# Overlapping the start of attention with the end of the gated delta rule for blocks 1 to 3: unit order, split key and value loads, and the semaphores around them

A Trainium2 kernel in raw Bass, reviewed for correctness before it was run.

## The reference

~~~python
import math
import jax, jax.numpy as jnp
from jax import lax
import numpy as np
D_MODEL = 1024
BATCH = 1
SEQ = 1024
DEPTH = 1
CHUNK = 64
GDN_HEADS = 4
GDN_DK = 128
GDN_DV = 128
GDN_QK = GDN_HEADS * GDN_DK
GDN_VW = GDN_HEADS * GDN_DV
CONV_K = 4
FX_HEADS = 8
FX_DH = 64
FX_W = FX_HEADS * FX_DH
Q_BLOCK = 128
PEER_HEADS = 8
PEER_NKEYS = 128
PEER_DKEY = 256
PEER_TOPK = 16
PEER_NEXPERTS = PEER_NKEYS * PEER_NKEYS
PEER_TOKEN_BLOCK = 128
DEEPNORM_ALPHA = (2.0 * DEPTH) ** 0.25
DEEPNORM_BETA = (8.0 * DEPTH) ** -0.25
IN_SIZES = (GDN_QK, GDN_QK, GDN_VW, GDN_VW, GDN_HEADS, GDN_HEADS, FX_W, FX_W, FX_W, FX_HEADS, D_MODEL, D_MODEL)
IN_WIDTH = sum(IN_SIZES)
IN_VALUE_SEGMENTS = (2, 8)
kernel_name = 'hybrid_gdn_fox_peer_deepnorm'
def _layernorm(x, g, b, eps=1e-5):
    xf = x.astype(jnp.float32)
    mu = jnp.mean(xf, axis=-1, keepdims=True)
    var = jnp.mean(jnp.square(xf - mu), axis=-1, keepdims=True)
    y = (xf - mu) * lax.rsqrt(var + eps) * g.astype(jnp.float32) + b.astype(jnp.float32)
    return y.astype(x.dtype)
def _l2norm(x, eps=1e-6):
    return x * lax.rsqrt(jnp.sum(jnp.square(x), axis=-1, keepdims=True) + eps)
def _causal_depthwise_conv(x, w):
    kw, c = w.shape
    return lax.conv_general_dilated(x, w[:, None, :].astype(x.dtype), window_strides=(1,), padding=[(kw - 1, 0)], dimension_numbers=('NWC', 'WIO', 'NWC'), feature_group_count=c)
def _gated_delta_rule(q, k, v, g, beta):
    b, h, s, dk = q.shape
    dv = v.shape[-1]
    n = s // CHUNK
    q = q.reshape(b, h, n, CHUNK, dk)
    k = k.reshape(b, h, n, CHUNK, dk)
    v = v.reshape(b, h, n, CHUNK, dv)
    g = g.reshape(b, h, n, CHUNK)
    beta = beta.reshape(b, h, n, CHUNK)
    gc = jnp.cumsum(g, axis=-1)
    tril = jnp.tril(jnp.ones((CHUNK, CHUNK), bool))
    strict = jnp.tril(jnp.ones((CHUNK, CHUNK), bool), -1)
    diff = gc[..., :, None] - gc[..., None, :]
    decay = jnp.where(tril, jnp.exp(jnp.where(tril, diff, 0.0)), 0.0)
    kb = k * beta[..., None]
    m = jnp.where(strict, jnp.einsum('bhnid,bhnjd->bhnij', kb, k) * decay, 0.0)
    a = m + jnp.eye(CHUNK, dtype=m.dtype)
    rhs = jnp.concatenate([v * beta[..., None], kb * jnp.exp(gc)[..., None]], axis=-1)
    sol = lax.linalg.triangular_solve(a, rhs, left_side=True, lower=True)
    u, w = sol[..., :dv], sol[..., dv:]
    qk = jnp.einsum('bhnid,bhnjd->bhnij', q, k) * decay
    qg = q * jnp.exp(gc)[..., None]
    glast = gc[..., -1]
    kd = k * jnp.exp(glast[..., None] - gc)[..., None]
    def step(state, inp):
        u_n, w_n, qk_n, qg_n, kd_n, gl_n = inp
        v_new = u_n - jnp.einsum('bhcd,bhde->bhce', w_n, state)
        o = jnp.einsum('bhcd,bhde->bhce', qg_n, state) + jnp.einsum('bhij,bhje->bhie', qk_n, v_new)
        state = state * jnp.exp(gl_n)[..., None, None] + jnp.einsum('bhcd,bhce->bhde', kd_n, v_new)
        return state, o
    xs = (jnp.moveaxis(u, 2, 0), jnp.moveaxis(w, 2, 0), jnp.moveaxis(qk, 2, 0), jnp.moveaxis(qg, 2, 0), jnp.moveaxis(kd, 2, 0), jnp.moveaxis(glast, 2, 0))
    s0 = jnp.zeros((b, h, dk, dv), jnp.float32)
    _, o = lax.scan(step, s0, xs)
    return jnp.moveaxis(o, 0, 2).reshape(b, h, s, dv)
def _gdn_branch(gq, gk, gv, gz, ga, gb, conv_w, a_log, dt_bias, norm_w, w_out):
    f32 = jnp.float32
    b, s, _ = gq.shape
    qkv = jax.nn.silu(_causal_depthwise_conv(jnp.concatenate([gq, gk, gv], axis=-1), conv_w))
    q, k, v = jnp.split(qkv, [GDN_QK, 2 * GDN_QK], axis=-1)
    q = _l2norm(q.reshape(b, s, GDN_HEADS, GDN_DK).transpose(0, 2, 1, 3).astype(f32)) * (GDN_DK ** -0.5)
    k = _l2norm(k.reshape(b, s, GDN_HEADS, GDN_DK).transpose(0, 2, 1, 3).astype(f32))
    v = v.reshape(b, s, GDN_HEADS, GDN_DV).transpose(0, 2, 1, 3).astype(f32)
    g = -jnp.exp(a_log.astype(f32)) * jax.nn.softplus(ga.astype(f32) + dt_bias.astype(f32))
    beta = jax.nn.sigmoid(gb.astype(f32))
    o = _gated_delta_rule(q, k, v, g.transpose(0, 2, 1), beta.transpose(0, 2, 1))
    o = o.transpose(0, 2, 1, 3)
    o = o * lax.rsqrt(jnp.mean(jnp.square(o), axis=-1, keepdims=True) + 1e-6) * norm_w.astype(f32)
    z = gz.reshape(b, s, GDN_HEADS, GDN_DV).astype(f32)
    o = (o * jax.nn.silu(z)).reshape(b, s, GDN_VW).astype(gq.dtype)
    return o @ w_out
def _forgetting_attention(q, k, v, log_f):
    s_len = q.shape[1]
    scale = FX_DH ** -0.5
    c = jnp.cumsum(log_f, axis=1).transpose(0, 2, 1)
    outs = []
    for i in range(s_len // Q_BLOCK):
        lo, hi = i * Q_BLOCK, (i + 1) * Q_BLOCK
        sc = jnp.einsum('bqhd,bkhd->bhqk', q[:, lo:hi], k[:, :hi]).astype(jnp.float32) * scale
        sc = sc + c[:, :, lo:hi, None] - c[:, :, None, :hi]
        causal = (lo + jnp.arange(Q_BLOCK))[:, None] >= jnp.arange(hi)[None, :]
        sc = jnp.where(causal, sc, -1e30)
        p = jax.nn.softmax(sc, axis=-1)
        outs.append(jnp.einsum('bhqk,bkhd->bqhd', p.astype(v.dtype), v[:, :hi]))
    return jnp.concatenate(outs, axis=1)
def _fox_branch(fq, fk, fv, ff, f_bias, w_out):
    b, s, _ = fq.shape
    q = fq.reshape(b, s, FX_HEADS, FX_DH)
    k = fk.reshape(b, s, FX_HEADS, FX_DH)
    v = fv.reshape(b, s, FX_HEADS, FX_DH)
    log_f = jax.nn.log_sigmoid(ff.astype(jnp.float32) + f_bias.astype(jnp.float32))
    o = _forgetting_attention(q, k, v, log_f).reshape(b, s, FX_W)
    return o @ w_out
def _peer(h, wq, keys, u_tab, v_tab):
    b, s, d = h.shape
    t = b * s
    hf = h.reshape(t, d)
    q = (hf @ wq).reshape(t, PEER_HEADS, 2, PEER_DKEY // 2)
    scores = jnp.einsum('thpd,hpnd->thpn', q, keys).astype(jnp.float32)
    top_s, top_i = lax.top_k(scores, PEER_TOPK)
    cand = top_s[:, :, 0, :, None] + top_s[:, :, 1, None, :]
    cand_idx = top_i[:, :, 0, :, None] * PEER_NKEYS + top_i[:, :, 1, None, :]
    best_s, best_pos = lax.top_k(cand.reshape(t, PEER_HEADS, PEER_TOPK * PEER_TOPK), PEER_TOPK)
    expert = jnp.take_along_axis(cand_idx.reshape(t, PEER_HEADS, PEER_TOPK * PEER_TOPK), best_pos, axis=-1)
    gate = jax.nn.softmax(best_s, axis=-1).astype(h.dtype)
    nb = t // PEER_TOKEN_BLOCK
    hk = PEER_HEADS * PEER_TOPK
    expert = expert.reshape(nb, PEER_TOKEN_BLOCK, hk)
    gate = gate.reshape(nb, PEER_TOKEN_BLOCK, hk)
    hb = hf.reshape(nb, PEER_TOKEN_BLOCK, d)
    def block(args):
        h_blk, e_blk, g_blk = args
        u = jnp.take(u_tab, e_blk, axis=0)
        act = jax.nn.gelu(jnp.einsum('td,tkd->tk', h_blk, u), approximate=False) * g_blk
        vv = jnp.take(v_tab, e_blk, axis=0)
        return jnp.einsum('tk,tkd->td', act, vv)
    y = lax.map(block, (hb, expert, gate))
    return y.reshape(b, s, d)
def _layer(h, w_in, gdn_conv_w, gdn_a_log, gdn_dt_bias, gdn_norm_w, fox_f_bias, w_out_gdn, w_out_fox, w_o, ln1_g, ln1_b, peer_wq, peer_keys, peer_u, peer_v, ln2_g, ln2_b):
    proj = h @ w_in
    splits = np.cumsum(IN_SIZES)[:-1].tolist()
    gq, gk, gv, gz, ga, gb, fq, fk, fv, ff, gate_a, gate_b = jnp.split(proj, splits, axis=-1)
    y_a = _gdn_branch(gq, gk, gv, gz, ga, gb, gdn_conv_w, gdn_a_log, gdn_dt_bias, gdn_norm_w, w_out_gdn)
    y_b = _fox_branch(fq, fk, fv, ff, fox_f_bias, w_out_fox)
    mix = jax.nn.sigmoid(gate_a) * y_a + jax.nn.sigmoid(gate_b) * y_b
    h = _layernorm(DEEPNORM_ALPHA * h + mix @ w_o, ln1_g, ln1_b)
    h = _layernorm(DEEPNORM_ALPHA * h + _peer(h, peer_wq, peer_keys, peer_u, peer_v), ln2_g, ln2_b)
    return h
def setup_inputs(seed: int = 0) -> dict:
    key = jax.random.key(seed)
    ks = jax.random.split(key, 20)
    f32 = jnp.float32
    L = DEPTH
    beta = DEEPNORM_BETA
    col_scale = np.ones((IN_WIDTH,), np.float32)
    off = np.cumsum((0,) + IN_SIZES)
    for seg in IN_VALUE_SEGMENTS:
        col_scale[off[seg]:off[seg + 1]] = beta
    nrm = jax.random.normal
    x = nrm(ks[0], (BATCH, SEQ, D_MODEL), f32)
    w_in = nrm(ks[1], (L, D_MODEL, IN_WIDTH), f32) * (D_MODEL ** -0.5) * jnp.asarray(col_scale)
    gdn_conv_w = nrm(ks[2], (L, CONV_K, 2 * GDN_QK + GDN_VW), f32) * (CONV_K ** -0.5)
    gdn_a_log = jnp.log(jax.random.uniform(ks[3], (L, GDN_HEADS), f32, 1.0, 16.0))
    dt = jnp.exp(jax.random.uniform(ks[4], (L, GDN_HEADS), f32, math.log(1e-3), math.log(1e-1)))
    gdn_dt_bias = dt + jnp.log(-jnp.expm1(-dt))
    gdn_norm_w = 1.0 + 0.02 * nrm(ks[5], (L, GDN_DV), f32)
    fox_f_bias = 2.0 + 0.1 * nrm(ks[6], (L, FX_HEADS), f32)
    w_out_gdn = nrm(ks[7], (L, GDN_VW, D_MODEL), f32) * (GDN_VW ** -0.5) * beta
    w_out_fox = nrm(ks[8], (L, FX_W, D_MODEL), f32) * (FX_W ** -0.5) * beta
    w_o = nrm(ks[9], (L, D_MODEL, D_MODEL), f32) * (D_MODEL ** -0.5) * beta
    ln1_g = 1.0 + 0.02 * nrm(ks[10], (L, D_MODEL), f32)
    ln1_b = 0.02 * nrm(ks[11], (L, D_MODEL), f32)
    peer_wq = nrm(ks[12], (L, D_MODEL, PEER_HEADS * PEER_DKEY), f32) * (D_MODEL ** -0.5)
    peer_keys = nrm(ks[13], (L, PEER_HEADS, 2, PEER_NKEYS, PEER_DKEY // 2), f32) * ((PEER_DKEY // 2) ** -0.5)
    peer_u = nrm(ks[14], (L, PEER_NEXPERTS, D_MODEL), f32) * (D_MODEL ** -0.5)
    peer_v = nrm(ks[15], (L, PEER_NEXPERTS, D_MODEL), f32) * beta
    ln2_g = 1.0 + 0.02 * nrm(ks[16], (L, D_MODEL), f32)
    ln2_b = 0.02 * nrm(ks[17], (L, D_MODEL), f32)
    return {'x': x, 'w_in': w_in, 'gdn_conv_w': gdn_conv_w, 'gdn_a_log': gdn_a_log, 'gdn_dt_bias': gdn_dt_bias, 'gdn_norm_w': gdn_norm_w, 'fox_f_bias': fox_f_bias, 'w_out_gdn': w_out_gdn, 'w_out_fox': w_out_fox, 'w_o': w_o, 'ln1_g': ln1_g, 'ln1_b': ln1_b, 'peer_wq': peer_wq, 'peer_keys': peer_keys, 'peer_u': peer_u, 'peer_v': peer_v, 'ln2_g': ln2_g, 'ln2_b': ln2_b}
def reference(x, w_in, gdn_conv_w, gdn_a_log, gdn_dt_bias, gdn_norm_w, fox_f_bias, w_out_gdn, w_out_fox, w_o, ln1_g, ln1_b, peer_wq, peer_keys, peer_u, peer_v, ln2_g, ln2_b):
    h = x
    for l in range(DEPTH):
        h = _layer(h, w_in[l], gdn_conv_w[l], gdn_a_log[l], gdn_dt_bias[l], gdn_norm_w[l], fox_f_bias[l], w_out_gdn[l], w_out_fox[l], w_o[l], ln1_g[l], ln1_b[l], peer_wq[l], peer_keys[l], peer_u[l], peer_v[l], ln2_g[l], ln2_b[l])
    return h
_drawn_inputs = setup_inputs
def setup_inputs(seed=0):
    import zlib
    import numpy as np
    out = dict(_drawn_inputs(seed))
    spreads = {}
    factors = {'gdn_norm_w': 4.391, 'fox_f_bias': 35.928, 'ln2_g': 8.16, 'ln2_b': 8.214}
    for name, (base, spread) in spreads.items():
        noise = np.random.default_rng([zlib.crc32(name.encode()), seed]).standard_normal(out[name].shape)
        drawn = base * np.exp(spread * noise) if base else spread * noise
        out[name] = __import__('jax').numpy.asarray(drawn.astype(out[name].dtype))
    for name, factor in factors.items():
        out[name] = (out[name] * factor).astype(out[name].dtype)
    return out
~~~

## The kernel before

This version passed the check below.

Parts that the change does not touch are left out, as marked.

~~~python
import concourse.bass as bass
from concourse import mybir
from contextlib import ExitStack
F32 = mybir.dt.float32
U32 = mybir.dt.uint32
ALU = mybir.AluOpType
ACT = mybir.ActivationFunctionType
AX = mybir.AxisListType
D = 1024
SEQ = 1024
P = 128
KB = D // P
T = 256
NB = SEQ // T
TT = T // P
NT = SEQ // P
GH = 4
FH = 8
FD = 64
PH = 8
TOPK = 16
SEL = PH * TOPK
ALPHA = 2.0 ** 0.25
NEG = -3.0e38
ROWS = 96
BETA0, FOX0 = 32, 64
LEVELS = 6
MA = (FH // 2) * 2 * TT
ARENA = 16134
NR = 18
NX = 9
NU, NQ = 16, 8
PHASE = 4
LAG = 8
SECOND, VSECOND = 160, 64
NCAND = 2 * TOPK // 2 + (TOPK - 1) * TOPK // 2
PROJECT = ([("sm", 0), ("sv", 0)] + [("conv", c) for c in range(13)] + [("z", 0), ("z", 1), ("rT", 0)]
           + [("fqk", c) for c in range(8)] + [("fv", 0), ("fv", 1)])
DELTA = [u for c in range(TT) for u in
         ([] if c else [("nrm", 0)]) + [("prod", c)] + [v for l in range(LEVELS) for v in [("lev", LEVELS * c + l)] + ([("og", c - 1)] if c and l == 1 else [])]
         + [("wu", c), ("ws", c), ("o", c)]] + [("og", TT - 1)]
ATTEND = [u for m in range(MA + 1) for u in (("att", m), ("ato", m))] + [("ot", 0)]
MERGE = [("mix", i) for i in range(8)] + [("wo", i) for i in range(2 * TT)] + [("ln", tt) for tt in range(TT)]
PASSES = [[u for i in range(PH * k, PH * k + PH) for u in (("top", 2 * i), ("top", 2 * i + 1), ("cand", i), ("sel", i))] + [("idx", k)]
          for k in range(TT)]
CHOOSE = [u for i in range(PH) for u in (("top", 2 * i), ("top", 2 * i + 1), ("cand", i), ("sel", i))] + [("idx", 0)]
def order():
# ... lines 48 to 54 left out
        units.append((kind, 0, i))
        upto = (n + 1) * len(beside) // (len(DELTA) - 1)
        here, done = beside[done:upto], upto
        if (kind, i) in gates:
            m = 2 * gates.index((kind, i))
            half = (len(here) + 1) // 2
            here = here[:half] + [("gt", m)] + here[half:] + [("gt", m + 1)]
        units += [(k, 0, j) for k, j in here]
    units += [(kind, 0, i) for kind, i in ATTEND[-1:] + MERGE]
    for b in range(NB):
        if b:
            late, done = PASSES[1][:-1] if b == 1 else [], 0
            for n, (kind, i) in enumerate(DELTA):
                units.append((kind, b, i))
                upto = min(len(late), max(0, n - 1) * len(late) // (len(DELTA) - 4))
                units += [(k, 0, j) for k, j in late[done:upto]]
                done = max(done, upto)
            assert done == len(late)
            units += [("idx", 0, 1)] if b == 1 else []
            units += [(kind, b, i) for kind, i in ATTEND + MERGE]
        after = PROJECT if b + 1 < NB else []
        done = 0
        choose = CHOOSE if b else PASSES[0]
        for n, (kind, i) in enumerate(choose):
            units.append((kind, b, i))
            upto = min(len(after), max(0, (n - 1) * len(after) // (len(choose) - 4)))
            units += [(k, b + 1, j) for k, j in after[done:upto]]
            done = max(done, upto)
        assert done == len(after)
    return units
UNITS = order()
SHARE = {"sm": 1.0, "sv": 7.0, "nrm": 6.0, "conv": 3.5, "z": 5.0, "rT": 1.5, "fqk": 3.5, "fv": 5.0, "prod": 12.0, "lev": 5.0, "wu": 4.0,
# ... lines 87 to 164 left out
DOTS, TOKS, DOTTED, BEGUN, SUMMED, FETCH, UPOS, VPOS = pace()
U_AT, V_AT = {p: k for k, p in enumerate(UPOS)}, {p: k for k, p in enumerate(VPOS)}
# ... lines 167 to 180 left out
WEIGHED = [s - 1 for s in BEGUN]
SLOT, BEFORE, WIDE = slots()
PLACED = UNITS.index(("idx", NB - 1, 0)) + 1
PITEMS = ([("sm", 0)] + [("qkv", c) for c in range(12)] + [("z", q) for q in range(4)]
# ... lines 185 to 204 left out
LOADS = item_loads()
# ... lines 206 to 211 left out
def build(nc, x, xT, w_qkv, w_z, w_sm, w_fqk, w_fv, w_mix, w_out, w_pq, conv_w, bias96, alog96,
          norm_w, ln, eu, ev, out):
    ctx = ExitStack()
    with ctx:
        def sb(name, shape, dt=F32):
            return ctx.enter_context(nc.sbuf_tensor(name, shape, dt))
        def sem(name):
            return ctx.enter_context(nc.semaphore(name))
        def sems(name, n=2):
            return [sem(f"{name}{i}") for i in range(n)]
        def dram(name, *shape):
            return nc.dram_tensor(name, list(shape), F32, kind="Internal").ap()
        banks = ctx.enter_context(nc.psum_tensor("banks", [P, 8 * 512], F32))
        B = [banks[:, 512 * i:512 * (i + 1)] for i in range(8)]
        BY = B[6:8]
# ... lines 227 to 318 left out
        PICK = [(tv0, ti0, tf0, cand0, bv0, bi0, gsum0, pos0, fab0, top10, eq0)] + [
            (tv, ti, tf, cand, bv, bi, gsum, pos, fab, top1, eq)] * (NB - 1)
        EIDF = [eidf[:, 0:1, :], eidf1]
# ... lines 322 to 326 left out
        MT, QK = r.take(GH, P), r.take(GH, P)
        X, Tm = r.take(GH, P), r.take(GH, P)
        Pm = r.take(GH, P)
        MS = r.take(2, GH, P)
# ... lines 331 to 359 left out
        GB = [(B[2], B[5])] * 5 + [(B[0], B[1])] * 3
# ... lines 361 to 365 left out
        PN, PF = [BY] + [B[4:6]] * (NB - 1), [BY] + [B[2:4]] * (NB - 1)
        SB = [[BY[0], BY[0]]] + [[banks[:, 0:1024], banks[:, 1024:2048]]] * (NB - 1)
        TB = [BY[1:2]] + [B[4:6]] * (NB - 1)
        assert r.at <= ARENA - KB * T
        r = Region(after_fq)
        mixT = r.take(KB, T)
        h1 = r.take(TT, D)
        assert r.at <= after_z
        ln1B = Region(after_x).take(2, D)
        r = Region(after_rows)
        sg = r.take(2, 2, T)
        mt = r.take(2, T)
        s_const, s_cst, s_cst2, s_ln2 = sem("s_const"), sem("s_cst"), sem("s_cst2"), sem("s_ln2")
        s_xT, s_xTm, s_xn = sem("s_xT"), sem("s_xTm"), sem("s_xn")
        s_w = [sems(f"s_w{i}_", 4) for i in range(2)]
        s_proj, s_raw, s_conv, s_silu = sem("s_proj"), sems("s_raw"), sems("s_conv"), sems("s_silu")
        s_taps, s_cv = sem("s_taps"), sem("s_cv")
        s_nat, s_natev = sem("s_nat"), sems("s_natev")
        s_smE, s_smU, s_smL, s_smX = (sem(n) for n in ("s_smE", "s_smU", "s_smL", "s_smX"))
        s_rows, s_rowst, s_rT, s_rTe, s_gb = (sem(n) for n in ("s_rows", "s_rowst", "s_rT", "s_rTe", "s_gb"))
        g = {k: sem("g_" + k) for k in (
            "sq", "ssum", "norm", "qk", "diff", "exps", "prod", "scaled", "kbg", "x0", "t0p",
            "t0", "ms", "lp", "lpe", "tp", "tx", "lt", "lx", "wu", "wte", "ws", "vn", "o", "S",
            "osc", "og", "ogt", "oT", "QK")}
        s_fev, s_fkst, s_fvst = sems("s_fev"), sems("s_fkst"), sem("s_fvst")
        s_att, s_qa = sems("s_att"), sem("s_qa")
        s_S, s_sc, s_ex = sems("s_S"), sems("s_sc"), sems("s_ex")
        s_T, s_Te, s_O, s_Oe, s_On = sem("s_T"), sem("s_Te"), sem("s_O"), sem("s_Oe"), sem("s_On")
        s_OT, s_OTe = sem("s_OT"), sem("s_OTe")
        s_ga, s_gb2, s_sga, s_sg, s_yb, s_mix = (sems(n) for n in ("s_ga", "s_gb2", "s_sga", "s_sg", "s_yb", "s_mix"))
        s_var, s_std, s_h1, s_h1st = sem("s_var"), sem("s_std"), sem("s_h1"), sem("s_h1st")
        s_hT, s_hTe = sem("s_hT"), sem("s_hTe")
        s_pq, s_pqe, s_scr, s_sce, s_top = (sem(n) for n in ("s_pq", "s_pqe", "s_scr", "s_sce", "s_top"))
        s_gx, s_gxe, s_sel, s_iT, s_ixT = (sem(n) for n in ("s_gx", "s_gxe", "s_sel", "s_iT", "s_ixT"))
        s_urow, s_quad, s_dot, s_vq = sems("s_urow", NU), sems("s_quad", NQ), sem("s_dot"), sem("s_vq")
        s_hp, s_gel, s_wm, s_wT, s_w32, s_yev = (sem(n) for n in ("s_hp", "s_gel", "s_wm", "s_wT", "s_w32", "s_yev"))
        s_yv, s_ys, s_y, s_out, s_h = sem("s_yv"), sem("s_ys"), sem("s_y"), sems("s_out", 3), sems("s_hc", 3)
        block = ctx.enter_context(nc.Block())
        def flat(v):
            return v.rearrange("p a b -> p (a b)")
        def place(p):
# ... lines 407 to 414 left out
        PB = 25
        MIXED = {"sm": 1, "conv": 2, "z": 14, "fqk": 16, "fv": 24}
# ... lines 417 to 419 left out
        def _(sp):
# ... lines 421 to 430 left out
            def fetch_xT(b):
                sp.dma_start(xTs[b], xT[:, b * T:(b + 1) * T].rearrange("(k p) t -> p k t", p=P)).then_inc(s_xT, 16)
            def next_items(b, first, n):
                for item in range(first + 4, first + 4 + n):
                    if item < len(PITEMS):
                        fetch(*PITEMS[item])
            def sm_(b, i):
                sp.wait_ge(s_proj, projected(b, "sm", 0))
                next_items(b, 0, 1)
            def conv(b, c):
                if c < 12:
                    sp.wait_ge(s_proj, projected(b, "conv", c))
                    next_items(b, 1 + c, 1)
                if b == 0 and c in (9, 11):
# ... lines 445 to 448 left out
            def z(b, i):
                sp.wait_ge(s_proj, projected(b, "z", i))
                next_items(b, 13 + 2 * i, 2)
            def fqk(b, c):
                sp.wait_ge(s_proj, projected(b, "fqk", c))
                next_items(b, 17 + c, 1)
            def gates(tile):
                for dst, r0 in ((gB, 0), (bB, BETA0)):
                    for h in range(GH):
                        sp.dma_start(dst[:, h, :], d_rows[r0 + h:r0 + h + 1, tile * P:(tile + 1) * P]
                                     .to_broadcast([P, P])).then_inc(s_gb, 16)
            def rT(b, i):
                sp.wait_ge(s_rowst, 16 * (b + 1))
                for j in range(2):
                    sp.wait_ge(s_mix[j], 4 * b)
                gates(TT * b)
            def gt(b, m):
                i, k = divmod(m, 2)
                if k:
                    sp.wait_ge(s_gb2[i % 2], i // 2 + 1)
                    if i + 2 < 8:
                        fetch("gt", i + 2)
                    elif i == 7:
                        fetch("wo", 0)
            def prod(b, c):
                if c == 0 and b:
                    sp.wait_ge(s_scr, PH * b)
                    fetch("mix", 0)
                if c == 0 and b:
                    sp.wait_ge(s_proj, PB * (b + 1))
                    fetch("mix", 1)
            def wu(b, c):
                if c + 1 < TT:
                    sp.wait_ge(g["wu"], TT * b + c + 1)
                    gates(TT * b + c + 1)
            def head(b, i):
                W, par, row = T * (b + 1), i % 2, FOX0 + 2 * i
                sp.dma_start(kh[b][0:FD, par, :, 0:W], d_fk[i, :, 0:W].rearrange("(j p) w -> p j w", j=2)
                             ).then_inc(s_att[par], 16)
                sp.dma_start(kh[b][FD:FD + 1, par, :, 0:W], d_rows[row:row + 2, 0:W].rearrange("(a j) w -> a j w", a=1)
                             ).then_inc(s_att[par], 16)
                sp.dma_start(vh[b][:, par, 0:W // P, :], d_fv[0:W, i * P:(i + 1) * P]
                             .rearrange("(k p) d -> p k d", p=P)).then_inc(s_att[par], 16)
            def att(b, m):
                i, mm = m // 4, m % 4
                if m == 0:
                    if b == 1:
                        sp.wait_ge(s_sel, TT * PH)
                        for k in range(2):
                            sp.dma_start(ln2B[:, k, :], ln[2 + k:3 + k, :].to_broadcast([P, D])).then_inc(s_ln2, 16)
                    if b:
                        sp.wait_ge(g["oT"], TT * (b + 1))
                    for j in range(2):
                        sp.wait_ge(s_fkst[j], 16 * 2 * (b + 1))
                    sp.wait_ge(s_fvst, 32 * (b + 1))
                    head(b, 0)
                    if b:
                        sp.dma_start(xTm[b], xT[:, b * T:(b + 1) * T].rearrange("(k p) t -> p k t", p=P)
                                     ).then_inc(s_xTm, 16)
                    else:
                        sp.wait_ge(s_proj, PB)
                        for n in range(4):
                            fetch("mo", n)
                if mm == 0 and i + 1 < FH // 2:
                    sp.wait_ge(s_O, MA * b + m)
                    head(b, i + 1)
            def ot(b, i):
                sp.wait_ge(s_Oe, MA * (b + 1))
                sp.wait_ge(g["oT"], TT * (b + 1))
                sp.dma_start(h1, x[b * T:(b + 1) * T, :].rearrange("(t p) d -> p t d", p=P)).then_inc(s_xn, 16)
                for k in range(2):
                    sp.dma_start(ln1B[:, k, :], ln[k:k + 1, :].to_broadcast([P, D])).then_inc(s_xn, 16)
                if b + 1 < NB:
                    fetch_xT(b + 1)
            def mix(b, i):
                sp.wait_ge(s_yb[i % 2], 4 * b + i // 2 + 1)
# ... lines 525 to 554 left out
                    scored(b, 0)
            def cand_(b, i):
                if i + 1 < PH:
                    scored(b, i + 1)
            fetch_xT(0)
            for item in range(2):
                fetch(*PITEMS[item])
            for dst, src in ((cw[:, :, :], conv_w), (bias_c[:, :], bias96), (alog_c[:, :], alog96),
                             (norm_c[:, :], norm_w.rearrange("a p -> p a"))):
                sp.dma_start(dst, src).then_inc(s_cst, 16)
            for item in range(2, 4):
                fetch(*PITEMS[item])
            work = {"sm": sm_, "conv": conv, "z": z, "fqk": fqk, "rT": rT, "prod": prod, "wu": wu, "att": att, "gt": gt,
                    "ot": ot, "mix": mix, "wo": wo, "ln": ln_, "top": top, "cand": cand_}
            for kind, b, i in UNITS:
                if kind in work:
                    work[kind](b, i)
            for n in range(3):
                sp.wait_ge(s_out[n], 16 * len(range(n, NT, 3)))
        @block.gpsimd
        def _(pool):
            pool.memset(fcarry[:, :], 0.0)
            pool.memset(halo[:, :, :], 0.0).then_inc(s_const, 1)
            pool.memset(eps_l2[:, :], 1e-6)
            pool.memset(ones[:, :], 1.0)
# ... lines 580 to 606 left out
            pool.drain()
            pool.memset(wide32[:, :], 0.0).then_inc(s_const, 1)
            def place_free(p):
                if p == WIDE:
# ... lines 611 to 648 left out
        def _(act):
            act.wait_ge(s_cst, 16 * 4)
            act.activation(alog_c[:, :], alog_c[:, :], ACT.Exp).then_inc(s_cst2, 1)
            def spread(n, f):
                at = 128 * PHASE * (f % 2)
# ... lines 654 to 688 left out
            def sv(b, i):
                act.wait_ge(s_smE, b + 1)
                act.activation(sm[2], sm[1], ACT.Exp, scale=-1.0)
                act.activation(sm[5], sm[0], ACT.Exp, scale=-1.0).then_inc(s_smX, 1)
                act.wait_ge(s_smU, b + 1)
                act.activation(sm[4], sm[3], ACT.Ln).then_inc(s_smL, 1)
            def conv(b, c):
                if b:
                    if c == 0:
# ... lines 698 to 700 left out
                if c < 12:
                    act.wait_ge(s_proj, projected(b, "conv", c))
                    act.wait_ge(s_conv[c % 2], c // 2)
                    act.activation(raw[b][:, c % 2, 3:T + 3], B[2 + c % 2][:, 0:T], ACT.Copy).then_inc(s_raw[c % 2], 1)
# ... lines 705 to 707 left out
            def conv_on_pe(b, c):
                ci = 12 * (b - 1) + c
                if c < 12:
                    r = c % 2
                    act.wait_ge(s_proj, projected(b, "conv", c))
                    act.wait_ge(s_cv, max(0, ci - 1))
                    act.activation(raw[b][:, r, 3:T + 3], B[2 + r][:, 0:T], ACT.Copy)
# ... lines 715 to 727 left out
            def z(b, i):
                if i == 1:
                    act.wait_ge(s_proj, projected(b, "z", 1))
                    for tt in range(TT):
                        act.activation(zs[:, tt, :], PN[b][tt][:, :], ACT.Silu).then_inc(s_natev[tt], 1)
            def rT(b, i):
                act.wait_ge(s_rT, b + 1)
                act.activation(rowsT[:, :, :], B[5][:, 0:TT * ROWS].rearrange("p (a b) -> p a b", a=TT),
                               ACT.Copy).then_inc(s_rTe, 1)
            def fqk(b, c):
                i = c // 2
                act.wait_ge(s_proj, projected(b, "fqk", c))
                if c % 2 == 0:
                    act.activation(fqS[:, i, :], PF[b][0][:, 0:T], ACT.Copy, scale=FD ** -0.5).then_inc(s_fev[0], 1)
                else:
                    act.wait_ge(s_fkst[i % 2], 16 * (2 * b + i // 2))
                    act.activation(fkst[b][:, i % 2, :], PF[b][1][:, 0:T], ACT.Copy).then_inc(s_fev[1], 1)
                    act.wait_ge(s_fev[1], 4 * b + i + 1)
                    act.dma_start(d_fk[i, :, b * T:(b + 1) * T], fkst[b][:, i % 2, :]).then_inc(s_fkst[i % 2], 16)
            def fv(b, i):
                if i == 1:
# ... lines 749 to 798 left out
            def wu(b, c):
                act.wait_ge(g["wu"], TT * b + c + 1)
                act.activation(flat(wT), B[1][:, :], ACT.Copy, scale=-1.0).then_inc(g["wte"], 1)
            def ws(b, c):
                act.wait_ge(g["ws"], TT * b + c + 1)
                act.activation(flat(vn), B[2][:, :], ACT.Copy).then_inc(g["vn"], 1)
            def o_(b, c):
                act.wait_ge(g["o"], TT * b + c + 1)
# ... lines 807 to 813 left out
                for h in range(GH):
                    last = act.activation(o[:, h, :], B[4][:, h * P:(h + 1) * P], ACT.Copy, scale=rs4[:, h:h + 1])
                last.then_inc(g["osc"], 1)
            def og_(b, c):
                n = TT * b + c
                act.wait_ge(g["ogt"], n + 1)
                act.activation(oTg[:, :, c * P:(c + 1) * P],
                               B[3][:, :].rearrange("p (a b) -> p a b", a=GH), ACT.Copy, scale=norm_c[:, :]
                               ).then_inc(g["oT"], 1)
            def queries_of(b, i, j):
                act.activation(qa[b][0:FD, j, :], fqS[FD * j:FD * (j + 1), i, :], ACT.Copy).then_inc(s_qa, 1)
            def att(b, m):
                i, mm = divmod(m, 2 * TT)
                if m == 0:
# ... lines 828 to 843 left out
                if m < MA:
# ... lines 845 to 848 left out
                    act.activation(sx[b][:, r, 0:w], SB[b][r][:, 0:w], ACT.Exp, bias=nm[:, r:r + 1],
                                   accum_out=rsum[:, m % TT, head:head + 1]).then_inc(s_ex[r], 1)
                if m < MA and mm == 0 and i:
                    queries_of(b, i, 1)
# ... lines 853 to 860 left out
            def ot(b, i):
                for tt in range(TT):
                    act.wait_ge(s_OT, TT * b + tt + 1)
                    act.activation(oTf[b][:, :, tt * P:(tt + 1) * P],
                                   B[4 + tt % 2][:, :].rearrange("p (a b) -> p a b", a=4), ACT.Copy).then_inc(s_OTe, 1)
            def gt(b, m):
                i, k = divmod(m, 2)
                act.wait_ge((s_ga, s_gb2)[k][i % 2], i // 2 + 1)
# ... lines 869 to 886 left out
            def queries(it):
                act.wait_ge(s_pq, it + 1)
                act.wait_ge(s_scr, it)
                act.activation(flat(qp), B[0][:, :], ACT.Copy).then_inc(s_pqe, 1)
            def scores(it):
                act.wait_ge(s_scr, it + 1)
# ... lines 893 to 941 left out
        def _(dve):
            dve.wait_ge(s_const, 1)
            dve.wait_ge(s_cst, 16 * 4)
            dve.wait_ge(s_cst2, 1)
            dve.tensor_scalar(alog_c[:, :], alog_c[:, :], -1.0, None, ALU.mult)
            dve.drain()
# ... lines 948 to 971 left out
                dve.reciprocal(mean_var[:, 1:2], mean_var[:, 1:2])
                dve.drain()
                dve.tensor_scalar(v, v, mean_var[:, 0:1], mean_var[:, 1:2], ALU.subtract, ALU.mult)
                dve.drain()
                dve.tensor_tensor(v, v, gb[:, 0, :], ALU.mult)
                dve.drain()
                return dve.tensor_tensor(v, v, gb[:, 1, :], ALU.add)
            def experts(s):
                for n in range(NT):
                    y = h_cur[:, n % 3, :]
                    if s == SUMMED[n] + 2:
                        dve.wait_ge(s_ys, n + 1)
                        dve.wait_ge(s_ln2, 32)
                        normed(y, ln2B, pmv).then_inc(s_y, 1)
                    if s == SUMMED[n] + 1:
                        dve.wait_ge(s_vq, (P // 4) * (n + 1))
                        for k in range(2):
                            last = dve.scalar_tensor_tensor(y[:, k * 512:(k + 1) * 512], y[:, k * 512:(k + 1) * 512],
                                                            ALPHA, BY[k][:, :], ALU.mult, ALU.add)
                        last.then_inc(s_yev, 1)
                        dve.drain()
                        moments(y, pst, pmv).then_inc(s_yv, 1)
                    if s == DOTTED[n] + 1:
                        dve.wait_ge(s_gel, n + 1)
                        dve.tensor_tensor(wgt[:, :], wgt[:, :], gate[:, n % (2 * TT), :, :].rearrange("p h k -> p (h k)"),
# ... lines 997 to 1011 left out
            def sv(b, i):
                dve.wait_ge(s_proj, projected(b, "sm", 0))
                dve.wait_ge(s_rowst, 16 * b)
                V, A, E, U, L, XS = sm
# ... lines 1016 to 1050 left out
                dve.tensor_tensor_scan(rows[FOX0:FOX0 + FH, :], onesr[FOX0:FOX0 + FH, :], U[FOX0:FOX0 + FH, :],
                                       fcarry[FOX0:FOX0 + FH, :], ALU.mult, ALU.add).then_inc(s_rows, 1)
                dve.drain()
                dve.tensor_copy(fcarry[FOX0:FOX0 + FH, :], rows[FOX0:FOX0 + FH, T - 1:T])
            def conv(b, c):
                if c == 12 or b:
                    return
# ... lines 1058 to 1070 left out
            def nrm(b, i):
                if b == 0:
                    dve.wait_ge(s_const, 2)
                if b:
                    dve.wait_ge(s_ixT, transposed(TT * b - TT))
# ... lines 1076 to 1080 left out
                dve.tensor_tensor(sq, qkvS[:, 0:8, :], qkvS[:, 0:8, :], ALU.mult).then_inc(g["sq"], 1)
            def prod(b, c):
                n = TT * b + c
                part = slice(c * P, (c + 1) * P)
# ... lines 1085 to 1102 left out
                if c == 0 and b:
                    dve.wait_ge(s_fvst, 32 * (b + 1))
                dve.tensor_tensor(DTs, DT, strict[:, None, :].to_broadcast([P, GH, P]), ALU.mult)
            def lev(b, cl):
                c, l = divmod(cl, LEVELS)
                n = TT * b + c
                dve.drain()
                if l == 0:
                    dve.wait_ge(g["prod"], n + 1)
                    dve.tensor_tensor(flat(MT), B[4][:, :], flat(DTs), ALU.mult)
                    dve.drain()
                    dve.tensor_tensor(X, MT, levmask[:, 0:1, :].to_broadcast([P, GH, P]), ALU.mult)
                    dve.drain()
                    dve.tensor_tensor(X, ident[:, None, :].to_broadcast([P, GH, P]), X, ALU.add).then_inc(g["x0"], 1)
                    for k in range(2):
                        dve.tensor_tensor(MS[:, k, :, :], MT, levmask[:, k + 1:k + 2, :].to_broadcast([P, GH, P]),
                                          ALU.mult).then_inc(g["ms"], 1)
                    dve.tensor_tensor(flat(QK), B[5][:, :], flat(DT), ALU.mult).then_inc(g["QK"], 1)
                elif l + 1 < LEVELS:
                    dve.wait_ge(g["lp"], n * LEVELS + l)
                    dve.tensor_tensor(MS[:, (l + 1) % 2, :, :], MT, levmask[:, l + 2:l + 3, :].to_broadcast([P, GH, P]),
                                      ALU.mult).then_inc(g["ms"], 1)
            def o_(b, c):
                dve.wait_ge(g["o"], TT * b + c + 1)
                for h in range(GH):
                    last = dve.scalar_tensor_tensor(state[:, h, :], state[:, h, :], egB[:, h, P - 1:P],
                                                    B[5][:, h * P:(h + 1) * P], ALU.mult, ALU.add)
                last.then_inc(g["S"], 1)
            def og_(b, c):
                n = TT * b + c
                dve.wait_ge(g["osc"], n + 1)
                dve.wait_ge(s_natev[c], 4 * b + 1)
                dve.tensor_tensor(flat(o), flat(o), zs[:, c, :], ALU.mult).then_inc(g["og"], 1)
            def att(b, m):
                if m < MA:
                    r, w = m % 2, (TT * b + m % TT + 1) * P
# ... lines 1139 to 1141 left out
            def ot(b, i):
# ... lines 1143 to 1145 left out
                for tt in range(TT):
                    v = Osb[b][:, tt, :].rearrange("p (h d) -> p h d", h=FH)
                    dve.tensor_tensor(v, v, rsum[:, tt, :, None].to_broadcast([P, FH, FD]), ALU.mult).then_inc(s_On, 1)
            def gated0(i):
                dve.wait_ge(s_sga[i % 2], i // 2 + 1)
# ... lines 1151 to 1153 left out
                dve.reciprocal(sg0[:, i, :, :], sg0[:, i, :, :])
            def gt(b, m):
                i, k = divmod(m, 2)
                if k and i:
# ... lines 1158 to 1257 left out
        def _(pe):
# ... lines 1259 to 1292 left out
            def item(name, n, k):
                return weights(name, n).rearrange("p (k c) -> p k c", k=k)
            def sm_(b, i):
                pe.wait_ge(s_xT, 16 * (b + 1))
                arrived(b, "sm", 0)
# ... lines 1298 to 1300 left out
                block_mm(B[4][0:ROWS, 0:T], w, xTs[b]).then_inc(s_proj, 1)
            def conv(b, c):
                if c < 12:
                    arrived(b, "qkv", c)
# ... lines 1305 to 1328 left out
            def z(b, i):
# ... lines 1330 to 1333 left out
                by_token(b, "z", i)
            def rT(b, i):
                if b == 0:
                    pe.wait_ge(s_const, 2)
                pe.wait_ge(s_rows, b + 1)
                if b:
# ... lines 1340 to 1343 left out
                last.then_inc(s_rT, 1)
            def fqk(b, c):
                arrived(b, "fqk", c)
                if c < 2:
                    pe.wait_ge(s_raw[c], 6 * (b + 1))
                    pe.wait_ge(s_natev[c], 4 * b + 1)
                pe.wait_ge(s_fev[c % 2], 4 * b + c // 2)
                block_mm(PF[b][c % 2][:, 0:T], item("fqk", c, KB), xTs[b]).then_inc(s_proj, 1)
            def fv(b, i):
                if i == 0:
# ... lines 1354 to 1358 left out
            def nrm(b, i):
# ... lines 1360 to 1368 left out
                pe.wait_ge(g["sq"], b + 1)
                pe.wait_ge(g["oT"], TT * b)
                for k in range(4):
                    pe.matmul(B[k][:, :], ones[:, :], flat(sq[:, 2 * k:2 * k + 2, :]), start=True, stop=True
                              ).then_inc(g["ssum"], 1)
            def prod(b, c):
                n = TT * b + c
                part = slice(c * P, (c + 1) * P)
# ... lines 1377 to 1382 left out
                if c:
                    pe.wait_ge(g["osc"], n)
                    pe.wait_ge(g["S"], n)
                heads(B[4], kn, kbT)
                heads(B[5], kn, qn).then_inc(g["prod"], 1)
            def lev(b, cl):
                c, l = divmod(cl, LEVELS)
                n = TT * b + c
                if l == 0:
                    pe.wait_ge(g["x0"], n + 1)
                    transpose4(B[1], X).then_inc(g["t0p"], 1)
                    pe.wait_ge(g["t0"], n + 1)
# ... lines 1395 to 1397 left out
                if l:
                    pe.wait_ge(g["tx"], n * (LEVELS - 1) + l)
                heads(B[4], MS[:, l % 2, :, :], Tm, start=False).then_inc(g["lp"], 1)
                pe.wait_ge(g["lpe"], now + 1)
# ... lines 1402 to 1405 left out
                heads(B[0], Pm, X).then_inc(g["lt"], 1)
            def wu(b, c):
                n = TT * b + c
                pe.wait_ge(g["lx"], n * LEVELS + LEVELS)
                pe.wait_ge(g["kbg"], n + 1)
                if b == 0 and c == TT - 1:
                    pe.wait_ge(s_sga[0], 3)
                    pe.wait_ge(s_sg[0], 3)
                heads(B[1], kbg, X)
                heads(B[2], X, vb, stop=False).then_inc(g["wu"], 1)
            def ws(b, c):
                n = TT * b + c
                pe.wait_ge(g["wte"], n + 1)
                pe.wait_ge(g["S"], n)
                heads(B[2], wT, state, start=False).then_inc(g["ws"], 1)
            def o_(b, c):
                pe.wait_ge(g["vn"], TT * b + c + 1)
                pe.wait_ge(g["QK"], TT * b + c + 1)
                for h in range(GH):
                    s = slice(h * P, (h + 1) * P)
                    pe.matmul(B[4][:, s], qg[:, h, :], state[:, h, :], start=True, stop=False)
                    pe.matmul(B[4][:, s], QK[:, h, :], vn[:, h, :], start=False, stop=True)
                heads(B[5], kd, vn).then_inc(g["o"], 1)
            def og_(b, c):
                n = TT * b + c
                pe.wait_ge(g["og"], n + 1)
                if c + 1 < TT:
                    pe.wait_ge(g["scaled"], n + 2)
                transpose4(B[3], o).then_inc(g["ogt"], 1)
            def att(b, m):
                if m == 0 and b:
                    pe.wait_ge(g["oT"], TT * (b + 1))
                    pe.wait_ge(g["S"], TT * (b + 1))
                elif m == 0:
                    for k in range(2):
                        pe.wait_ge(s_natev[k], 2)
                if m < MA:
                    i, mm, r = m // 4, m % 4, m % 2
                    j, qt = divmod(mm, TT)
                    w = (TT * b + qt + 1) * P
                    if mm == 0:
                        pe.wait_ge(s_att[i % 2], 48 * ((4 * b + i) // 2 + 1))
                    if qt == 0:
                        pe.wait_ge(s_qa, FH * b + 2 * i + j + 1)
                    pe.wait_ge(s_ex[r], (MA // 2) * b + m // 2)
                    if b == 0:
                        pe.wait_ge(s_ex[1 - r], (m + 1) // 2)
                    for k0 in range(0, w, 512):
                        k1 = min(w, k0 + 512)
                        pe.matmul(SB[b][r][:, k0:k1], qa[b][0:FD + 1, j, qt * P:(qt + 1) * P],
                                  kh[b][0:FD + 1, i % 2, j, k0:k1], start=True, stop=(k1 < w))
                    pe.matmul(SB[b][r][:, w - P:w], ident[:, :], negup[:, :], start=False, stop=True).then_inc(s_S[r], 1)
                if m:
                    i, mm, r = (m - 1) // 4, (m - 1) % 4, (m - 1) % 2
                    j, qt = divmod(mm, TT)
                    nk = TT * b + qt + 1
                    pe.wait_ge(s_ex[r], (MA // 2) * b + (m - 1) // 2 + 1)
                    pe.wait_ge(s_Oe, MA * b + m - 1)
                    for k in range(nk):
                        last = pe.transpose(TB[b][k // 4][:, (k % 4) * P:(k % 4 + 1) * P],
                                            sx[b][:, r, k * P:(k + 1) * P], ident[:, :])
                    last.then_inc(s_T, 1)
            def ato(b, m):
                if m:
                    i, mm = (m - 1) // 4, (m - 1) % 4
                    j, qt = divmod(mm, TT)
                    nk = TT * b + qt + 1
                    pe.wait_ge(s_Te, MA * b + m)
                    for k in range(nk):
                        last = pe.matmul(TB[b][0][:, 0:FD], pT[b][:, k, :], vh[b][:, i % 2, k, FD * j:FD * (j + 1)],
                                         start=(k == 0), stop=(k == nk - 1))
                    last.then_inc(s_O, 1)
            def gt(b, m):
                i, k = divmod(m, 2)
                arrived(b, "gt", i)
                if i == 0:
                    pe.wait_ge(g["scaled"], TT)
                    pe.wait_ge(g["kbg"], TT)
                else:
                    pe.wait_ge((s_sga, s_sg)[k][(i - 1) % 2], (i - 1) // 2 + 1)
                block_mm(GB[i][k][:, 0:T], item("gt", i, 16), xTs[b], k0=8 * k).then_inc((s_ga, s_gb2)[k][i % 2], 1)
            def ot(b, i):
                pe.wait_ge(g["oT"], TT * (b + 1))
                pe.wait_ge(g["S"], TT * (b + 1))
                if b == 1:
# ... lines 1491 to 1494 left out
            def mix(b, i):
                j, done = i % 2, 4 * b + i // 2
                if i == 0:
                    pe.wait_ge(s_OTe, TT * (b + 1))
                    pe.wait_ge(s_xTm, 16 * b)
                pe.wait_ge(s_mix[j], done)
                if b == 0:
# ... lines 1502 to 1510 left out
                ba_, bo_, bb_ = (B[3 * j + k][:, 0:T] for k in range(3))
                block_mm(ba_, w, xTm[b]).then_inc(s_ga[j], 1)
                block_mm(bo_, w, oTg, nk=4, k0=16)
                block_mm(bb_, w, xTm[b], k0=8).then_inc(s_gb2[j], 1)
                pe.wait_ge(s_sga[j], done + 1)
                block_mm(ba_, w, oTf[b], nk=4, k0=20).then_inc(s_yb[j], 1)
# ... lines 1517 to 1580 left out
def kernel(x, w_in, gdn_conv_w, gdn_a_log, gdn_dt_bias, gdn_norm_w, fox_f_bias, w_out_gdn, w_out_fox,
# ... lines 1582 to 1621 left out
    aps = {k: nc.dram_tensor("in_" + k, v.shape, mybir.dt.from_np(v.dtype), kind="ExternalInput").ap()
           for k, v in arrays.items()}
    out = nc.dram_tensor("out", (SEQ, D), F32, kind="ExternalOutput").ap()
# ... lines 1625 to 1628 left out
~~~

## The change

For blocks after the first, the last delta-rule unit `("og", TT - 1)` moves behind `("att", 0)`, so the first attention scores fill the wait for the output scaling and transpose. To allow this, the head load is split. Keys for head 0 are fetched during the second tile's levels (`first_keys`), values after the last state update, and head 1 with `xTm` after the final `oT`. Values get their own semaphore pair `s_vh`. The two semaphores that cost are recovered by folding `s_ln2` into `s_cst` and dropping `g["QK"]`, whose ordering the level semaphores already give.

~~~diff
--- before.py
+++ after.py
@@ -63,16 +63,16 @@
     units += [(kind, 0, i) for kind, i in ATTEND[-1:] + MERGE]
     for b in range(NB):
         if b:
             late, done = PASSES[1][:-1] if b == 1 else [], 0
-            for n, (kind, i) in enumerate(DELTA):
+            for n, (kind, i) in enumerate(DELTA[:-1]):
                 units.append((kind, b, i))
                 upto = min(len(late), max(0, n - 1) * len(late) // (len(DELTA) - 4))
                 units += [(k, 0, j) for k, j in late[done:upto]]
                 done = max(done, upto)
             assert done == len(late)
             units += [("idx", 0, 1)] if b == 1 else []
-            units += [(kind, b, i) for kind, i in ATTEND + MERGE]
+            units += [(kind, b, i) for kind, i in ATTEND[:1] + DELTA[-1:] + ATTEND[1:] + MERGE]
         after = PROJECT if b + 1 < NB else []
         done = 0
         choose = CHOOSE if b else PASSES[0]
         for n, (kind, i) in enumerate(choose):
@@ -374,9 +374,9 @@
         ln1B = Region(after_x).take(2, D)
         r = Region(after_rows)
         sg = r.take(2, 2, T)
         mt = r.take(2, T)
-        s_const, s_cst, s_cst2, s_ln2 = sem("s_const"), sem("s_cst"), sem("s_cst2"), sem("s_ln2")
+        s_const, s_cst, s_cst2 = sem("s_const"), sem("s_cst"), sem("s_cst2")
         s_xT, s_xTm, s_xn = sem("s_xT"), sem("s_xTm"), sem("s_xn")
         s_w = [sems(f"s_w{i}_", 4) for i in range(2)]
         s_proj, s_raw, s_conv, s_silu = sem("s_proj"), sems("s_raw"), sems("s_conv"), sems("s_silu")
         s_taps, s_cv = sem("s_taps"), sem("s_cv")
@@ -385,11 +385,11 @@
         s_rows, s_rowst, s_rT, s_rTe, s_gb = (sem(n) for n in ("s_rows", "s_rowst", "s_rT", "s_rTe", "s_gb"))
         g = {k: sem("g_" + k) for k in (
             "sq", "ssum", "norm", "qk", "diff", "exps", "prod", "scaled", "kbg", "x0", "t0p",
             "t0", "ms", "lp", "lpe", "tp", "tx", "lt", "lx", "wu", "wte", "ws", "vn", "o", "S",
-            "osc", "og", "ogt", "oT", "QK")}
+            "osc", "og", "ogt", "oT")}
         s_fev, s_fkst, s_fvst = sems("s_fev"), sems("s_fkst"), sem("s_fvst")
-        s_att, s_qa = sems("s_att"), sem("s_qa")
+        s_att, s_vh, s_qa = sems("s_att"), sems("s_vh"), sem("s_qa")
         s_S, s_sc, s_ex = sems("s_S"), sems("s_sc"), sems("s_ex")
         s_T, s_Te, s_O, s_Oe, s_On = sem("s_T"), sem("s_Te"), sem("s_O"), sem("s_Oe"), sem("s_On")
         s_OT, s_OTe = sem("s_OT"), sem("s_OTe")
         s_ga, s_gb2, s_sga, s_sg, s_yb, s_mix = (sems(n) for n in ("s_ga", "s_gb2", "s_sga", "s_sg", "s_yb", "s_mix"))
@@ -476,41 +476,57 @@
                     fetch("mix", 0)
                 if c == 0 and b:
                     sp.wait_ge(s_proj, PB * (b + 1))
                     fetch("mix", 1)
+            def lev(b, cl):
+                if b and cl == LEVELS + 1:
+                    first_keys(b)
             def wu(b, c):
                 if c + 1 < TT:
                     sp.wait_ge(g["wu"], TT * b + c + 1)
                     gates(TT * b + c + 1)
-            def head(b, i):
+            def keys(b, i):
                 W, par, row = T * (b + 1), i % 2, FOX0 + 2 * i
                 sp.dma_start(kh[b][0:FD, par, :, 0:W], d_fk[i, :, 0:W].rearrange("(j p) w -> p j w", j=2)
                              ).then_inc(s_att[par], 16)
                 sp.dma_start(kh[b][FD:FD + 1, par, :, 0:W], d_rows[row:row + 2, 0:W].rearrange("(a j) w -> a j w", a=1)
                              ).then_inc(s_att[par], 16)
+            def values(b, i):
+                W, par = T * (b + 1), i % 2
                 sp.dma_start(vh[b][:, par, 0:W // P, :], d_fv[0:W, i * P:(i + 1) * P]
-                             .rearrange("(k p) d -> p k d", p=P)).then_inc(s_att[par], 16)
+                             .rearrange("(k p) d -> p k d", p=P)).then_inc(s_vh[par], 16)
+            def head(b, i):
+                keys(b, i)
+                values(b, i)
+            def first_keys(b):
+                sp.wait_ge(g["x0"], TT * (b + 1))
+                for j in range(2):
+                    sp.wait_ge(s_fkst[j], 16 * 2 * (b + 1))
+                keys(b, 0)
             def att(b, m):
                 i, mm = m // 4, m % 4
                 if m == 0:
                     if b == 1:
                         sp.wait_ge(s_sel, TT * PH)
                         for k in range(2):
-                            sp.dma_start(ln2B[:, k, :], ln[2 + k:3 + k, :].to_broadcast([P, D])).then_inc(s_ln2, 16)
+                            sp.dma_start(ln2B[:, k, :], ln[2 + k:3 + k, :].to_broadcast([P, D])).then_inc(s_cst, 16)
+                    sp.wait_ge(s_fvst, 32 * (b + 1))
                     if b:
-                        sp.wait_ge(g["oT"], TT * (b + 1))
-                    for j in range(2):
-                        sp.wait_ge(s_fkst[j], 16 * 2 * (b + 1))
-                    sp.wait_ge(s_fvst, 32 * (b + 1))
-                    head(b, 0)
-                    if b:
-                        sp.dma_start(xTm[b], xT[:, b * T:(b + 1) * T].rearrange("(k p) t -> p k t", p=P)
-                                     ).then_inc(s_xTm, 16)
+                        sp.wait_ge(g["S"], TT * (b + 1))
+                        values(b, 0)
                     else:
+                        for j in range(2):
+                            sp.wait_ge(s_fkst[j], 16 * 2 * (b + 1))
+                        head(b, 0)
                         sp.wait_ge(s_proj, PB)
                         for n in range(4):
                             fetch("mo", n)
-                if mm == 0 and i + 1 < FH // 2:
+                        head(b, 1)
+                if m == 1 and b:
+                    sp.wait_ge(g["oT"], TT * (b + 1))
+                    head(b, 1)
+                    sp.dma_start(xTm[b], xT[:, b * T:(b + 1) * T].rearrange("(k p) t -> p k t", p=P)).then_inc(s_xTm, 16)
+                if mm == 0 and 0 < i < FH // 2 - 1:
                     sp.wait_ge(s_O, MA * b + m)
                     head(b, i + 1)
             def ot(b, i):
                 sp.wait_ge(s_Oe, MA * (b + 1))
@@ -563,9 +579,9 @@
                              (norm_c[:, :], norm_w.rearrange("a p -> p a"))):
                 sp.dma_start(dst, src).then_inc(s_cst, 16)
             for item in range(2, 4):
                 fetch(*PITEMS[item])
-            work = {"sm": sm_, "conv": conv, "z": z, "fqk": fqk, "rT": rT, "prod": prod, "wu": wu, "att": att, "gt": gt,
+            work = {"sm": sm_, "conv": conv, "z": z, "fqk": fqk, "rT": rT, "prod": prod, "lev": lev, "wu": wu, "att": att, "gt": gt,
                     "ot": ot, "mix": mix, "wo": wo, "ln": ln_, "top": top, "cand": cand_}
             for kind, b, i in UNITS:
                 if kind in work:
                     work[kind](b, i)
@@ -980,9 +996,9 @@
                 for n in range(NT):
                     y = h_cur[:, n % 3, :]
                     if s == SUMMED[n] + 2:
                         dve.wait_ge(s_ys, n + 1)
-                        dve.wait_ge(s_ln2, 32)
+                        dve.wait_ge(s_cst, 16 * 6)
                         normed(y, ln2B, pmv).then_inc(s_y, 1)
                     if s == SUMMED[n] + 1:
                         dve.wait_ge(s_vq, (P // 4) * (n + 1))
                         for k in range(2):
@@ -1116,9 +1132,9 @@
                     dve.tensor_tensor(X, ident[:, None, :].to_broadcast([P, GH, P]), X, ALU.add).then_inc(g["x0"], 1)
                     for k in range(2):
                         dve.tensor_tensor(MS[:, k, :, :], MT, levmask[:, k + 1:k + 2, :].to_broadcast([P, GH, P]),
                                           ALU.mult).then_inc(g["ms"], 1)
-                    dve.tensor_tensor(flat(QK), B[5][:, :], flat(DT), ALU.mult).then_inc(g["QK"], 1)
+                    dve.tensor_tensor(flat(QK), B[5][:, :], flat(DT), ALU.mult)
                 elif l + 1 < LEVELS:
                     dve.wait_ge(g["lp"], n * LEVELS + l)
                     dve.tensor_tensor(MS[:, (l + 1) % 2, :, :], MT, levmask[:, l + 2:l + 3, :].to_broadcast([P, GH, P]),
                                       ALU.mult).then_inc(g["ms"], 1)
@@ -1419,9 +1435,8 @@
                 pe.wait_ge(g["S"], n)
                 heads(B[2], wT, state, start=False).then_inc(g["ws"], 1)
             def o_(b, c):
                 pe.wait_ge(g["vn"], TT * b + c + 1)
-                pe.wait_ge(g["QK"], TT * b + c + 1)
                 for h in range(GH):
                     s = slice(h * P, (h + 1) * P)
                     pe.matmul(B[4][:, s], qg[:, h, :], state[:, h, :], start=True, stop=False)
                     pe.matmul(B[4][:, s], QK[:, h, :], vn[:, h, :], start=False, stop=True)
@@ -1433,9 +1448,8 @@
                     pe.wait_ge(g["scaled"], n + 2)
                 transpose4(B[3], o).then_inc(g["ogt"], 1)
             def att(b, m):
                 if m == 0 and b:
-                    pe.wait_ge(g["oT"], TT * (b + 1))
                     pe.wait_ge(g["S"], TT * (b + 1))
                 elif m == 0:
                     for k in range(2):
                         pe.wait_ge(s_natev[k], 2)
@@ -1443,9 +1457,9 @@
                     i, mm, r = m // 4, m % 4, m % 2
                     j, qt = divmod(mm, TT)
                     w = (TT * b + qt + 1) * P
                     if mm == 0:
-                        pe.wait_ge(s_att[i % 2], 48 * ((4 * b + i) // 2 + 1))
+                        pe.wait_ge(s_att[i % 2], 32 * ((4 * b + i) // 2 + 1))
                     if qt == 0:
                         pe.wait_ge(s_qa, FH * b + 2 * i + j + 1)
                     pe.wait_ge(s_ex[r], (MA // 2) * b + m // 2)
                     if b == 0:
@@ -1469,8 +1483,10 @@
                 if m:
                     i, mm = (m - 1) // 4, (m - 1) % 4
                     j, qt = divmod(mm, TT)
                     nk = TT * b + qt + 1
+                    if mm == 0:
+                        pe.wait_ge(s_vh[i % 2], 16 * ((4 * b + i) // 2 + 1))
                     pe.wait_ge(s_Te, MA * b + m)
                     for k in range(nk):
                         last = pe.matmul(TB[b][0][:, 0:FD], pT[b][:, k, :], vh[b][:, i % 2, k, FD * j:FD * (j + 1)],
                                          start=(k == 0), stop=(k == nk - 1))
~~~

## The check

The check is the build for the chip, then a run in the instruction-level simulator with its race detector on. The run must end, and the outputs must be finite and agree with the reference within bounds. The ways it can end:

A. it passes
B. a data race: two accesses to the same memory (SBUF, PSUM or DRAM) that nothing orders, a PSUM bank conflict among them
C. a semaphore race: a wait that different increments can meet, or an increment or clear that is not ordered with a wait and can change what the wait sees
D. deadlock or hang: instructions wait on each other for ever, whether the build finds the cycle, the simulator stops, or the run times out
E. NaN or inf turns up in an output or on the way
F. wrong values: finite, but they differ from the reference by more than the check allows
G. a read of memory that was never written or still holds another tile's data, or an access out of bounds
H. the build refuses the kernel: no space, an operand or instruction that the hardware rules do not allow, or a check of the builder such as low-precision accumulation
I. the chip stops the program with an error

## The review, before the run

**PSUM banks around the moved unit (highest risk).** For b ≥ 1, `SB[b]` is `[banks[:, 0:1024], banks[:, 1024:2048]]`. Even m therefore writes B[0] and B[1], and odd m writes B[2] and B[3]. The `og` unit transposes into B[3] (`transpose4(B[3], o).then_inc(g["ogt"], 1)`). ScalarE then reads all of B[3] into `oTg` and increments `g["oT"]`.

The new PE order is att(b,0), og(b,1), ato(b,0), att(b,1).
- att(b,0) writes B[0] and B[1]. Their last readers are covered by the `g["lx"]` and `g["wte"]` waits. Safe.
- og(b,1) writes B[3], which att(b,0) does not touch. Safe.
- ato(b,0) does nothing, because of `if m:`.
- att(b,1) has mm=1 and qt=1, so it skips the `s_att` and `s_qa` waits. Its only wait before the score matmuls is `pe.wait_ge(s_ex[r], (MA // 2) * b + m // 2)`, which is `s_ex[1] >= 8*b`. The previous block already met that.

The width at m=1 is `(TT * b + qt + 1) * P`.
- b=1: 512 columns, B[2] only. `vn` covers B[2].
- b=2: 768 columns, so columns 512:768 and the mask matmul at 640:768 land in B[3].
- b=3: 1024 columns, all of B[3].

The old code waited for `g["oT"] >= TT * (b + 1)` at m == 0, after `og`. That wait had to leave m == 0, because there it would now block forever. No equivalent was added on PE at m == 1; only SP gained one. So from block 2, PE can write B[3] while ScalarE still reads it for `oTg`.

The later `s_ex[0]` wait in the same unit comes after these matmuls, and it names an Exp that ScalarE issues before its own `og`. It gives no order. The Trainium skill's "PSUM — Partial Sum Buffer" page says engines must be kept apart by bank and quadrant, with nothing arbitrating. The B[2] matmul runs first, so the values may survive, but no semaphore orders the pair. Only an expert step on PE that happened to wait for later ScalarE work could close it. That would have to occur in both block 2 and block 3.

**`QK` without its semaphore.** The DVE write follows two `ms` increments. The third `ms` comes in the next level after `dve.drain()`. Provided the omitted PE level code waits for each `ms`, PE passes that third one at l=2, long before `o_`. Safe, and B[5] is covered the same way.

**`s_att` and `s_vh` counts.** Keys add 32 per head and values 16, two heads per parity per block. The waits `32 * ((4 * b + i) // 2 + 1)` and `16 * (...)` match. Reuse waits for `s_O >= MA*b + m` at i=1 and i=2, which means the earlier head of that parity is finished. Head 1 goes out after `oT`, and SP already waited for the previous block's `s_Oe`. Safe.

**`s_cst` merge.** The first four loads make 64. The two `ln2B` loads start after `s_sel`, which lies behind the early waits through `s_cst2`. The final wait of 96 needs all six. Safe.

**Deadlock.** `first_keys` waits for the second tile's `x0`. Its gate rows were issued at `wu(b,0)`, so it can complete. PE att(b,0) needs `S`, the keys and a query copy, and all of these precede `og` on their engines. An omitted ScalarE wait at m == 0 is the remaining doubt.

**SBUF reuse.** Keys now land after `x0`, and values after `S`. The arena overlaps of `kh`, `vh`, `qa` and `sx` with `DT`, `o` and `zs` are not visible. `DT` is still read after `x0`. Any fault here that leaves two accesses unordered would also be a data race.

**Semaphore budget and numerics.** Two are removed and two added. The arithmetic is unchanged.

Least trusted place: PE `att(b, 1)` writing B[3] for b = 2 and 3.

A 10%, B 77%, C 2%, D 5%, E 1%, F 2%, G 2%, H 1%, I 0%.

Forecast: B.

## The result

The version failed with a data race.

~~~text
PsumBankConflict: PSUM bank conflict (core 0): Activation READ(banks) and the earlier PE WRITE(banks) both use PSUM bank 3, partitions 0-31, and nothing orders them: the earlier instruction is PE instruction #4656 and engine Activation is only synchronized with PE instructions through #4645. Two engines may not access one 2048-byte PSUM bank within the same 32-partition quadrant at the same time, reads included and whether or not their bytes overlap (here partitions 0-127 on PE and 0-127 on Activation): the bank is one single-ported RAM per partition and the hardware does not arbitrate. On trn2 the NEFF runs to completion and NRT reports TRAINIUM_NC_ERROR_TYPE_PSUM_COLLISION (NRT_EXEC_COMPLETED_WITH_ERR, code 1004), a colliding read can return corrupted data and a colliding Activation or DVE write is mostly dropped; measured for every pairing of a PE write, an Activation read or write and a DVE read or write in one block, clean across quadrants and across banks. Order the two with a semaphore wait, or put them on different banks. (neuron-cc's scheduler fences such pairs, in a pass concourse does not run; Tile serializes the accesses to each PSUM bank.)
Prior Instruction I-25316 :  PE Matmult out=[dt.float32@banks_set+1920:[[4096, 128], [1, 128]]] in=[dt.float32@negup_set:[[128, 128], [1, 128]], dt.float32@ident_set:[[128, 128], [1, 128]]] start_tensor_calc=False stop_tensor_calc=True tile_size=(128, 128) tile_position=(0, 0)  update:S[s_S1]++1
Current Instruction I-12607 : ACT Activation wait:S[g_ogt]>=8 out=[dt.float32@arena_set+128:[[16134, 128], [256, 4], [1, 128]]] in=[dt.float32@banks_set+1536:[[4096, 128], [1, 512]], 0, dt.float32@norm_c_set:[[1, 128], [1, 1]], 0] func=ActivationFunctionType.Copy  update:S[g_oT]++1
~~~

## The repair

A later version passed the same check. Against the failing version:

~~~diff
--- before.py
+++ after.py
@@ -1444,18 +1444,20 @@
             def og_(b, c):
                 n = TT * b + c
                 pe.wait_ge(g["og"], n + 1)
                 if c + 1 < TT:
                     pe.wait_ge(g["scaled"], n + 2)
                 transpose4(B[3], o).then_inc(g["ogt"], 1)
             def att(b, m):
                 if m == 0 and b:
                     pe.wait_ge(g["S"], TT * (b + 1))
+                elif m == 1 and b:
+                    pe.wait_ge(g["oT"], TT * (b + 1))
                 elif m == 0:
                     for k in range(2):
                         pe.wait_ge(s_natev[k], 2)
                 if m < MA:
                     i, mm, r = m // 4, m % 4, m % 2
                     j, qt = divmod(mm, TT)
                     w = (TT * b + qt + 1) * P
                     if mm == 0:
                         pe.wait_ge(s_att[i % 2], 32 * ((4 * b + i) // 2 + 1))
~~~

## Why

**The fault.** The change puts `("og", TT - 1)` after `("att", 0)` for blocks 1 to 3 and removes `pe.wait_ge(g["oT"], TT * (b + 1))` from PE's `att`. While `og` came before `att`, that wait at m == 0 kept every score matmul of the block behind ScalarE's `og` read of B[3]. In the new order it could not stay at m == 0, because PE would wait there for an increment that depends on its own later `og` transposes. No PE wait took its place at m == 1, the first `att` unit after `og` (`ato` with m = 0, which comes between, does nothing on PE).

**The trip.** ScalarE's instruction waits for `g_ogt>=8`. In `og_` that wait is `n + 1` with `n = TT * b + c`, so n = 7, which is b = 3, c = 1. It reads 512 columns from 1536, which is all of B[3].

The PE instruction is the mask matmul (`ident`, `negup`) writing 128 columns at 1920. For odd m in block 3, `SB[b][1]` starts at 1024 and w = (2·3 + 1 + 1)·128 = 1024. So `w - P` is 896, and 1024 + 896 = 1920, inside B[3].

The unit is m = 1. At m = 3 PE would need `s_ex[1] >= 25`, and ScalarE raises that count to 25 only with its Exp for m = 1, which it issues after `og`.

**The order of events.**
1. PE's `og(3,1)` transposes into B[3] and raises `g["ogt"]` to 8.
2. PE goes on to `att(3,1)`. Here mm = 1 and qt = 1, so the `s_att` and `s_qa` waits are skipped.
3. `s_ex[1] >= 8·3 = 24` was already met by block 2.
4. The score matmul over columns 512:1024 and the mask matmul write B[3].
5. ScalarE's read of B[3] is tied only to the transposes, through `g["ogt"]`. Nothing ties it to these later writes.

The message calls the PE write the earlier of the two. In that order the Copy into `oTg` would take attention scores (masked in the last 128 columns) instead of transposed `o`.

Neither other wait helps. The `s_ex[0]` wait in the same unit follows the score matmuls and names an Exp that ScalarE issues before `og`. SP's new `g["oT"]` wait at m == 1 holds back DMAs, not PE.

**The repair.** All of it is `elif m == 1 and b:` with `pe.wait_ge(g["oT"], TT * (b + 1))`. For b = 3 it waits for 8, and the eighth increment of `g["oT"]` is attached to the very read that was in danger. PE therefore writes scores to B[3] only after that read has completed. This is a cure, not a silencing.

It makes no cycle. PE's `og` and ScalarE's `og` both precede `att(b, 1)` on their own engines. The scores of m = 0 still run before `og`, so that overlap is kept. In block 1 the m = 1 scores fill only B[2] (w = 512), so for B[3] alone the wait is not needed there.

**Not involved.** The key and value split with `s_vh`, `first_keys`, the merge of `s_ln2` into `s_cst` and the removal of `g["QK"]` all stand unchanged in the version that passed.

**Not settled.** Block 2 also writes B[3] at m = 1 (w = 768), yet the message names block 3. Which line left out above orders the pair in block 2 cannot be told from what is shown.

## On a chip

Yes, it could do harm. The Trainium skill's "PSUM — Partial Sum Buffer" page says a PE write and a ScalarE read of one bank and quadrant at the same time are not arbitrated: the run ends with status 1004 and the read mostly gets wrong data. By the code, even without an overlap in time, scores written before the read would replace the transposed output and give wrong values in `oTg`; no chip run is shown.

## The review in hindsight

The forecast was right, and so was the place. What decided it was counting the score width per block against `SB[b]`. That showed that m = 1 stays inside B[2] in block 1 but covers all of B[3] in block 3. The review then checked that the only wait ahead of those matmuls, `s_ex[1] >= 8*b`, was already met. It also saw that the old `g["oT"]` wait could not stay at m == 0, and that only SP had received one at m == 1.

One remark was too mild: "The B[2] matmul runs first, so the values may survive". It leans on one matmul's head start over a ScalarE read that nothing bounds. The message has the PE write, including the mask matmul after both score matmuls, ahead of the read.

The review named blocks 2 and 3 alike. The run confirms block 3 only.

## What to carry to other kernels

When a unit is moved past another on an in-order engine, list the PSUM banks it writes and find the wait that protected each bank's reader in the old order. If that wait has to leave its place, put it again before the first later write to the bank, on the engine that writes, and check what else it ordered between the two places. Work out tile widths for every trip: a slice that stays in one bank in an early block can reach the next bank in a later one. A wait on another engine's queue does not by itself hold the writing engine back, and a wait whose count was already met in an earlier trip does not order the other engine's accesses of the present trip.
